# Vector-engine ordering at the start of the SSD side work, and the Vector engine's count of feed-forward pair bodies

A Trainium2 kernel in raw Bass, reviewed for correctness before it was run.

## The reference

~~~python
import math
import jax, jax.numpy as jnp
from jax import lax
import numpy as np
D_MODEL = 2048
BATCH = 1
SEQ = 256
DEPTH = 1
D_FF = 5504
SSD_D_INNER = 2048
SSD_HEAD_DIM = 64
SSD_HEADS = SSD_D_INNER // SSD_HEAD_DIM
SSD_GROUPS = 4
SSD_HEADS_PER_GROUP = SSD_HEADS // SSD_GROUPS
SSD_STATE = 128
SSD_CONV = 4
SSD_CHUNK = 128
SSD_CONV_DIM = SSD_D_INNER + 2 * SSD_GROUPS * SSD_STATE
S5_WIDTH = 1024
S5_GROUP_SIZE = 16
S5_GROUPS = S5_WIDTH // S5_GROUP_SIZE
S5_STATE = 64
OFF_XBC = SSD_D_INNER
OFF_DT = OFF_XBC + SSD_CONV_DIM
OFF_U = OFF_DT + SSD_HEADS
OFF_GATES = OFF_U + S5_WIDTH
IN_COLS = OFF_GATES + 2 * D_MODEL
N_ADA = 9
EPS = 1e-6
kernel_name = "hybrid_ssd_s5_gated_macaron_block"
def rms_norm(x, g):
    xf = x.astype(jnp.float32)
    y = xf * lax.rsqrt(jnp.mean(xf * xf, axis=-1, keepdims=True) + EPS)
    return (y * g.astype(jnp.float32)).astype(x.dtype)
def modulate(x, g, shift, scale):
    return rms_norm(x, g) * (1 + scale) + shift
def swiglu(h, w_in, w_out):
    a, b = jnp.split(h @ w_in, 2, axis=-1)
    return (jax.nn.silu(a) * b) @ w_out
def causal_depthwise_conv(x, w, b):
    k_w = w.shape[0]
    s = x.shape[1]
    xp = jnp.pad(x, ((0, 0), (k_w - 1, 0), (0, 0)))
    out = b
    for k in range(k_w):
        out = out + xp[:, k:k + s] * w[k]
    return out
def ssd_mixer(xbc, z, dt_raw, conv_w, conv_b, dt_bias, a_log, d_skip, norm_w):
    f32 = jnp.float32
    bsz, s, _ = xbc.shape
    nc = s // SSD_CHUNK
    G, R, P, N, L = SSD_GROUPS, SSD_HEADS_PER_GROUP, SSD_HEAD_DIM, SSD_STATE, SSD_CHUNK
    xbc = jax.nn.silu(causal_depthwise_conv(xbc, conv_w, conv_b)).astype(f32)
    xs, bm, cm = jnp.split(xbc, [SSD_D_INNER, SSD_D_INNER + G * N], axis=-1)
    xs = xs.reshape(bsz, nc, L, G, R, P)
    bm = bm.reshape(bsz, nc, L, G, N)
    cm = cm.reshape(bsz, nc, L, G, N)
    dt = jax.nn.softplus(dt_raw.astype(f32) + dt_bias.astype(f32)).reshape(bsz, nc, L, G, R)
    a = -jnp.exp(a_log.astype(f32)).reshape(G, R)
    xdt = xs * dt[..., None]
    da_cs = jnp.cumsum(jnp.moveaxis(dt * a, 2, -1), axis=-1)
    causal = jnp.tril(jnp.ones((L, L), dtype=bool))
    seg = da_cs[..., :, None] - da_cs[..., None, :]
    decay_ls = jnp.exp(jnp.where(causal, seg, -jnp.inf))
    cb = jnp.einsum('bclgn,bcsgn->bcgls', cm, bm)
    y_diag = jnp.einsum('bcgls,bcgrls,bcsgrp->bclgrp', cb, decay_ls, xdt)
    decay_to_end = jnp.exp(da_cs[..., -1:] - da_cs)
    states = jnp.einsum('bclgn,bcgrl,bclgrp->bcgrpn', bm, decay_to_end, xdt)
    chunk_decay = jnp.exp(da_cs[..., -1])
    def step(h, inp):
        st, dec = inp
        return dec[..., None, None] * h + st, h
    h0 = jnp.zeros((bsz, G, R, P, N), f32)
    _, prev = lax.scan(step, h0, (jnp.moveaxis(states, 1, 0), jnp.moveaxis(chunk_decay, 1, 0)))
    prev = jnp.moveaxis(prev, 0, 1)
    y_off = jnp.einsum('bclgn,bcgrpn,bcgrl->bclgrp', cm, prev, jnp.exp(da_cs))
    y = y_diag + y_off + d_skip.astype(f32).reshape(G, R)[:, :, None] * xs
    y = y.reshape(bsz, s, G, R * P)
    yz = y * jax.nn.silu(z.astype(f32)).reshape(bsz, s, G, R * P)
    yz = yz * lax.rsqrt(jnp.mean(yz * yz, axis=-1, keepdims=True) + EPS)
    return (yz.reshape(bsz, s, SSD_D_INNER) * norm_w.astype(f32)).astype(z.dtype)
def s5_mixer(u, lambda_re, lambda_im, b_re, b_im, c_re, c_im, d_skip, log_dt):
    f32 = jnp.float32
    bsz, s, _ = u.shape
    uf = u.astype(f32).reshape(bsz, s, S5_GROUPS, S5_GROUP_SIZE)
    dt = jnp.exp(log_dt.astype(f32))[:, None]
    lr = jnp.minimum(lambda_re.astype(f32), -1e-4)
    li = lambda_im.astype(f32)
    mag = jnp.exp(lr * dt)
    ar = mag * jnp.cos(li * dt)
    ai = mag * jnp.sin(li * dt)
    den = lr * lr + li * li
    nr = ar - 1.0
    kr = (nr * lr + ai * li) / den
    ki = (ai * lr - nr * li) / den
    br = b_re.astype(f32)
    bi = b_im.astype(f32)
    bbar_re = kr[..., None] * br - ki[..., None] * bi
    bbar_im = kr[..., None] * bi + ki[..., None] * br
    bu_re = jnp.einsum('bsgi,gpi->bsgp', uf, bbar_re)
    bu_im = jnp.einsum('bsgi,gpi->bsgp', uf, bbar_im)
    a_re = jnp.broadcast_to(ar, bu_re.shape)
    a_im = jnp.broadcast_to(ai, bu_im.shape)
    def combine(e1, e2):
        a1r, a1i, b1r, b1i = e1
        a2r, a2i, b2r, b2i = e2
        return (a2r * a1r - a2i * a1i,
                a2r * a1i + a2i * a1r,
                a2r * b1r - a2i * b1i + b2r,
                a2r * b1i + a2i * b1r + b2i)
    _, _, s_re, s_im = lax.associative_scan(combine, (a_re, a_im, bu_re, bu_im), axis=1)
    y = (jnp.einsum('bsgp,gip->bsgi', s_re, c_re.astype(f32))
         - jnp.einsum('bsgp,gip->bsgi', s_im, c_im.astype(f32))
         + d_skip.astype(f32) * uf)
    return y.reshape(bsz, s, S5_WIDTH).astype(u.dtype)
def setup_inputs(seed: int = 0) -> dict:
    key = jax.random.key(seed)
    ks = jax.random.split(key, 40)
    f32 = jnp.float32
    def nrm(k, shape, scale):
        return jax.random.normal(k, shape, f32) * scale
    dt_ssd = jnp.exp(jax.random.uniform(ks[11], (DEPTH, SSD_HEADS), f32, math.log(1e-3), math.log(1e-1)))
    lam_im = (jnp.pi * jnp.arange(S5_STATE, dtype=f32))[None, None, :] + nrm(ks[16], (DEPTH, S5_GROUPS, S5_STATE), 0.01)
    return {
        "x": nrm(ks[0], (BATCH, SEQ, D_MODEL), 1.0),
        "c": nrm(ks[1], (BATCH, D_MODEL), 1.0),
        "w_ada": nrm(ks[2], (DEPTH, D_MODEL, N_ADA * D_MODEL), D_MODEL ** -0.5),
        "b_ada": nrm(ks[3], (DEPTH, N_ADA * D_MODEL), 0.01),
        "norm_ffn1": 1.0 + nrm(ks[4], (DEPTH, D_MODEL), 0.02),
        "w_ffn1_in": nrm(ks[5], (DEPTH, D_MODEL, 2 * D_FF), D_MODEL ** -0.5),
        "w_ffn1_out": nrm(ks[6], (DEPTH, D_FF, D_MODEL), D_FF ** -0.5),
        "norm_mix": 1.0 + nrm(ks[7], (DEPTH, D_MODEL), 0.02),
        "w_in": nrm(ks[8], (DEPTH, D_MODEL, IN_COLS), D_MODEL ** -0.5),
        "conv_w": nrm(ks[9], (DEPTH, SSD_CONV, SSD_CONV_DIM), SSD_CONV ** -0.5),
        "conv_b": nrm(ks[10], (DEPTH, SSD_CONV_DIM), 0.01),
        "dt_bias": dt_ssd + jnp.log(-jnp.expm1(-dt_ssd)),
        "a_log": jnp.log(jax.random.uniform(ks[12], (DEPTH, SSD_HEADS), f32, 1.0, 16.0)),
        "d_ssd": 1.0 + nrm(ks[13], (DEPTH, SSD_HEADS), 0.02),
        "ssd_norm_w": 1.0 + nrm(ks[14], (DEPTH, SSD_D_INNER), 0.02),
        "w_a_proj": nrm(ks[15], (DEPTH, SSD_D_INNER, D_MODEL), SSD_D_INNER ** -0.5),
        "s5_lambda_re": -0.5 + nrm(ks[17], (DEPTH, S5_GROUPS, S5_STATE), 0.01),
        "s5_lambda_im": lam_im,
        "s5_b_re": nrm(ks[18], (DEPTH, S5_GROUPS, S5_STATE, S5_GROUP_SIZE), (2 * S5_GROUP_SIZE) ** -0.5),
        "s5_b_im": nrm(ks[19], (DEPTH, S5_GROUPS, S5_STATE, S5_GROUP_SIZE), (2 * S5_GROUP_SIZE) ** -0.5),
        "s5_c_re": nrm(ks[20], (DEPTH, S5_GROUPS, S5_GROUP_SIZE, S5_STATE), (2 * S5_STATE) ** -0.5),
        "s5_c_im": nrm(ks[21], (DEPTH, S5_GROUPS, S5_GROUP_SIZE, S5_STATE), (2 * S5_STATE) ** -0.5),
        "s5_d": nrm(ks[22], (DEPTH, S5_GROUPS, S5_GROUP_SIZE), 1.0),
        "s5_log_dt": jax.random.uniform(ks[23], (DEPTH, S5_GROUPS), f32, math.log(1e-3), math.log(1e-1)),
        "w_b_glu": nrm(ks[24], (DEPTH, S5_WIDTH, 2 * D_MODEL), S5_WIDTH ** -0.5),
        "w_out": nrm(ks[25], (DEPTH, D_MODEL, D_MODEL), D_MODEL ** -0.5),
        "norm_ffn2": 1.0 + nrm(ks[26], (DEPTH, D_MODEL), 0.02),
        "w_ffn2_in": nrm(ks[27], (DEPTH, D_MODEL, 2 * D_FF), D_MODEL ** -0.5),
        "w_ffn2_out": nrm(ks[28], (DEPTH, D_FF, D_MODEL), D_FF ** -0.5),
        "norm_final": 1.0 + nrm(ks[29], (D_MODEL,), 0.02),
    }
def reference(x, c, w_ada, b_ada, norm_ffn1, w_ffn1_in, w_ffn1_out, norm_mix, w_in,
              conv_w, conv_b, dt_bias, a_log, d_ssd, ssd_norm_w, w_a_proj,
              s5_lambda_re, s5_lambda_im, s5_b_re, s5_b_im, s5_c_re, s5_c_im, s5_d, s5_log_dt,
              w_b_glu, w_out, norm_ffn2, w_ffn2_in, w_ffn2_out, norm_final):
    c_act = jax.nn.silu(c)
    for l in range(DEPTH):
        mods = (c_act @ w_ada[l] + b_ada[l])[:, None, :]
        (sh1, sc1, g1, sh2, sc2, g2, sh3, sc3, g3) = jnp.split(mods, N_ADA, axis=-1)
        h = modulate(x, norm_ffn1[l], sh1, sc1)
        x = x + 0.5 * g1 * swiglu(h, w_ffn1_in[l], w_ffn1_out[l])
        h = modulate(x, norm_mix[l], sh2, sc2)
        proj = h @ w_in[l]
        z, xbc, dt_raw, u, gates = jnp.split(proj, [OFF_XBC, OFF_DT, OFF_U, OFF_GATES], axis=-1)
        gate_a, gate_b = jnp.split(gates, 2, axis=-1)
        y_a = ssd_mixer(xbc, z, dt_raw, conv_w[l], conv_b[l], dt_bias[l], a_log[l], d_ssd[l], ssd_norm_w[l])
        p_a = y_a @ w_a_proj[l]
        y_b = s5_mixer(u, s5_lambda_re[l], s5_lambda_im[l], s5_b_re[l], s5_b_im[l],
                       s5_c_re[l], s5_c_im[l], s5_d[l], s5_log_dt[l])
        glu_a, glu_g = jnp.split(jax.nn.gelu(y_b) @ w_b_glu[l], 2, axis=-1)
        p_b = glu_a * jax.nn.sigmoid(glu_g)
        merged = jax.nn.sigmoid(gate_a) * p_a + jax.nn.sigmoid(gate_b) * p_b
        x = x + g2 * (merged @ w_out[l])
        h = modulate(x, norm_ffn2[l], sh3, sc3)
        x = x + 0.5 * g3 * swiglu(h, w_ffn2_in[l], w_ffn2_out[l])
    return rms_norm(x, norm_final)
_drawn_inputs = setup_inputs
def setup_inputs(seed=0):
    import zlib
    import numpy as np
    out = dict(_drawn_inputs(seed))
    spreads = {}
    factors = {'b_ada': 4.291,
     'norm_ffn1': 6.513,
     'norm_mix': 20.365,
     'conv_b': 64.0,
     'd_ssd': 200.0,
     'ssd_norm_w': 181.449,
     's5_lambda_re': 64.0,
     's5_lambda_im': 37.272,
     's5_b_re': 49.416,
     's5_b_im': 58.712,
     's5_c_re': 53.776,
     's5_c_im': 57.12,
     's5_log_dt': 49.888,
     'norm_ffn2': 31.13,
     'norm_final': 21.848}
    for name, (base, spread) in spreads.items():
        noise = np.random.default_rng([zlib.crc32(name.encode()), seed]).standard_normal(out[name].shape)
        drawn = base * np.exp(spread * noise) if base else spread * noise
        out[name] = __import__('jax').numpy.asarray(drawn.astype(out[name].dtype))
    for name, factor in factors.items():
        out[name] = (out[name] * factor).astype(out[name].dtype)
    return out
~~~

## The kernel before

This version failed with a data race:

~~~text
RaceCondition: Single-core race (core 0)
WRITE(xdt_67) without proper synchronization with prior op READ(ub_59) which is DVE instruction #1134, but this WRITE is only synchronized with DVE instructions through #1131.
Prior Instruction I-6724 : DVE TensorTensor wait:S[y_hi]>=1 out=[dt.float32r@ybs_63_set+256:[[4096, 128], [512, 8], [1, 256]]] in=[dt.float32@ub_59_set:[[2048, 128], [1, 2048]], dt.float32@ybs_63_set:[[4096, 128], [512, 8], [1, 256]]] op=AluOpType.subtract  update:S[y_lo]++1
Current Instruction I-6733 : DVE TensorTensor wait:S[x_tokens]>=1 out=[dt.float32@xdt_67_set:[[1024, 128], [1, 512]]] in=[dt.float32@mps_set:[[2048, 128], [1, 512]], dt.float32@dtv_130_set:[[64, 128], [1, 8], [0, 64]]] op=AluOpType.mult 
~~~

Parts that the change does not touch are left out, as marked.

~~~python
from contextlib import ExitStack
from itertools import chain as in_turn
import concourse.bass as bass
from concourse import mybir
F32 = mybir.dt.float32
F32R = mybir.dt.float32r
ACT = mybir.ActivationFunctionType
ALU = mybir.AluOpType
P = 128
D = 2048
S = 256
FF = 5504
NT = D // P
FT = FF // P
HEADS, HD, GROUPS, NST = 32, 64, 4, 128
HPG = HEADS // GROUPS
CONVD = D + 2 * GROUPS * NST
CT = CONVD // P
KW = 4
OFF_XBC = D
OFF_DT = OFF_XBC + CONVD
OFF_U = OFF_DT + HEADS
U = 1024
UT = U // P
S5G, S5I, S5P = 64, 16, 64
ST = S5G * S5P // P
OFF_GATES = OFF_U + U
EPS = 1e-6
COLS = 512
RING = 4
SPLIT = 2
PRE = 5
PRE_CHUNKS = (0, 4, 1, 5, 2, 6, 3, 7)
FF1 = 20
TWO_PI = 6.283185307179586
PI_A, PI_B = 6.28125, 0.0019350051879882812
PI_C = TWO_PI - PI_A - PI_B
ROUND = 1.5 * 2.0 ** 23
PI_IN = 3.1415925
class Phase:
    def __init__(self, name, weight, col, k_tiles, bodies, evac, moving, ada=False, pair=0, row=0,
                 narrow=False, start=0, gate=None, last=False, side=False, q0=0, norm=None, early=False):
        self.name, self.weight, self.col, self.bodies, self.evac = name, weight, col, bodies, evac
        self.moving, self.ada, self.pair, self.row, self.narrow = moving, int(ada), pair, row, narrow
        self.start, self.gate, self.last, self.side, self.q0 = start, gate, last, side, q0
        self.norm, self.early = norm, early
# ... lines 47 to 68 left out
def plan():
    def ffn(n, gate):
        win, wout = f"w_ffn{n}_in", f"w_ffn{n}_out"
        ada = n == 1
        first = [Phase("in", win, 0, NT, 1, "pair", "h", False, pair=FF, early=True),
                 Phase("in", win, COLS, NT, FF1 // 4 - 1, "pair", "h", True, pair=FF, start=4)] if ada else [
            Phase("in", win, 0, NT, 4, "pair", "h", True, pair=FF),
            Phase("in", win, 4 * COLS, NT, FF1 // 4 - 4, "pair", "h", False, pair=FF, start=16)]
        steps = [("gemm", first[0])]
        steps += [("gemm", first[1])]
        steps += [("gemm", Phase("out", wout, 0, FF1, 2, "resid", "ff", ada, gate=gate))]
        steps += [("gemm", p) for p in (
            Phase("in", win, FF1 * P, NT, (FT - FF1) // 4, "pair", "h", ada, pair=FF),
            Phase("in", win, (FT - 3) * P, NT, 1, "pair", "h", False, pair=FF, start=FT - 3 - FF1, narrow=True),
            Phase("out", wout, 0, FT - FF1, 2, "resid", "ff", 2 * ada, gate=gate, row=FF1 * P, last=(n == 2),
                  norm=1 if n == 1 else 3))]
        return steps
    return (
        [("prologue", None)] + ffn(1, 0) + [("norm", 1)]
        + [("gemm", Phase("u", "w_in", OFF_U, NT, 1, "copy", "h", True, side="u")),
# ... lines 89 to 91 left out
           ("gemm", Phase("gate_b", "w_in", OFF_GATES + D, NT, 2, "sig_b", "h", True, side="ssd")),
           ("gemm", Phase("b_glu", "w_b_glu", 0, U // P, 4, "glu", "yb", False, pair=D, side="ssd")),
           ("gemm", Phase("gate_a", "w_in", OFF_GATES, NT, 2, "sig_a", "h", True, side="ssd", last=True)),
           ("ssd_end", None),
# ... lines 96 to 99 left out
class Run:
    def __init__(self):
        self.n = self.m = self.q = self.c = self.p = self.pt = 0
def build(nc, a):
    steps = plan()
    with ExitStack() as ctx:
        small_base = [0]
        arena = ctx.enter_context(nc.sbuf_tensor("arena", [P, 53120], F32))
# ... lines 108 to 122 left out
        K = 1024
# ... lines 124 to 128 left out
        R = 112 * K
        W = R + 48 * K
# ... lines 131 to 147 left out
        V = R + 34 * K
# ... lines 149 to 152 left out
        E = [at(f"E{c}", V + (16 + 4 * c) * K, [P, HPG, P]) for c in range(2)]
# ... lines 154 to 164 left out
        Z = R + 64 * K
# ... lines 166 to 175 left out
        T = R + 80 * K
# ... lines 177 to 220 left out
        x_kept = nc.dram_tensor("x_kept", (P, NT * S), F32, kind="Internal").ap()
        rot_kept = nc.dram_tensor("rot_kept", (UT, P, 2, 4, S), F32, kind="Internal").ap()
        gps = ctx.enter_context(nc.psum_tensor("gps", [P, 2, 4, S], F32))
        mps = ctx.enter_context(nc.psum_tensor("mps", [P, 4, 512], F32))
        C_IN, N_FFN1, N_MIX, N_FFN2, N_FIN, N_SSD, CONV_B, S5_D = (pv[:, 0, i:i + w] for i, w in (
            (0, 16), (16, 16), (32, 16), (48, 16), (64, 16), (80, 16), (96, 24), (120, 8)))
        CONV_W = pv[:, 1, 0:96]
        LAM_RE = pv[:, 1, 96:128]
        B_ADA = pv[:, 2:4, :].rearrange("p a b -> p (a b)")[:, 0:9 * NT]
        LAM_IM = pv[:, 3, 16:48]
        NORMS = [N_FFN1, N_MIX, N_FFN2]
        sems = {}
        def sem(name):
            if name not in sems:
                sems[name] = ctx.enter_context(nc.semaphore(name))
# ... lines 236 to 247 left out
        def _(sync):
# ... lines 249 to 259 left out
            for kind, ph in steps:
# ... lines 261 to 275 left out
                elif kind == "gemm":
                    w = a[ph.weight][0][ph.row:ph.row + sum(ph.chunks) * P, :].rearrange("(k p) n -> p k n", p=P)
                    per = len(ph.stream)
                    def body(i, narrow=False):
                        for pos, (what, g, s) in enumerate(ph.stream):
# ... lines 281 to 285 left out
                            dst = raw[:, pos % RING, 0:kc, :]
                            if ph.evac == "pair":
                                width = COLS - P if ph.narrow else COLS
                                parts = [(dst[:, :, 0:width],
                                          w[:, k0:k0 + kc, bass.ds(ph.col + i * COLS + g * ph.pair, width)])]
                            elif ph.pair:
                                width = COLS // 2
                                col = ph.col + (i * 2 + g) * (COLS // 2)
                                parts = [(dst[:, :, h * COLS // 2:h * COLS // 2 + width],
                                          w[:, k0:k0 + kc, bass.ds(col + h * ph.pair, width)]) for h in range(2)]
                            else:
                                parts = [(dst, w[:, k0:k0 + kc, bass.ds(ph.col + (i * 2 + g) * COLS, COLS)])]
# ... lines 298 to 441 left out
        def _(act):
# ... lines 443 to 513 left out
            def evacuate(ph, i, g, m_end, q):
# ... lines 515 to 520 left out
                out = gps[:, b, :, :]
                if ph.evac == "pair":
                    width = COLS - P if ph.narrow else COLS
                    blocks = width // P
# ... lines 525 to 528 left out
                    else:
                        act.wait_ge(sem("ff_turned"), r.pt + i + 1)
                        turned = mps[:, 0:2, :].rearrange("p a (b s) -> p (a b) s", b=2)
                        act.activation(ffs[:, bass.ds(ph.start + 4 * i, blocks), 0, :], turned[:, 0:blocks, :], ACT.Copy
                                       ).then_inc(sem("ff_hi"), 1)
                elif ph.evac == "conv":
                    for j in range(4):
# ... lines 536 to 559 left out
            def early(ph, following):
# ... lines 561 to 563 left out
                evacuate(ph, 0, 1, 8, 1)
                r.q = r.p = r.pt = 1
            def gemm(ph, following, side, after_norm):
                n0, m0 = starts[id(ph)]
# ... lines 568 to 608 left out
                r.q += ph.bodies
                r.p += {"pair": ph.bodies, "glu": 2 * ph.bodies}.get(ph.evac, 0)
                r.pt += ph.bodies * (ph.evac == "pair")
            def tile_hi(k, f):
                act.wait_ge(sem("h_ready"), NT * k + f + 1)
# ... lines 614 to 771 left out
        def _(dve):
# ... lines 773 to 812 left out
            for ph in weights:
                starts[id(ph)] = (n, m)
                n += len(ph.stream) * ph.bodies
                m += 2 * ph.slabs * ph.bodies
            def first_slab(ph, s):
                n0, m0 = starts[id(ph)]
                lo(n0 // RING, s, m0 + s, s)
            def first_two(ph, i=None, side=iter(()), between=None):
                n0, m0 = starts[id(ph)]
                per = len(ph.stream)
                for s in range(2):
                    if s == 1 and between is not None:
                        multiply(*between)
                    if i is None:
                        lo(n0 // RING, s, m0 + s, s)
                    else:
                        lo(n0 // RING + (i + 1) * (per // RING), s, m0 + (i + 1) * 2 * ph.slabs + s, s)
                    next(side, None)
            def multiply(ph, m_end, q):
                width = COLS - P if ph.narrow else COLS
                dve.wait_ge(slab_done, m_end)
                dve.wait_ge(psum_free(0), q)
                dve.tensor_tensor(gated[:, :, 0:width], half[:, :, 0:width],
                                  gps[:, 1, :, :].rearrange("p (c h) s -> p c (h s)", c=2)[:, :, 0:width], ALU.mult
                                  ).then_inc(psum_free(1), 1)
            later = []
            def taps(i, g, part):
                n = 2 * i + g
                dve.wait_ge(sem("conv_first"), 4 * n + 2 * part + 2)
                for op in range(2 * (KW - 1)):
                    lag, j = op // 2 + 1, 2 * part + op % 2
                    t = 4 * n + j
                    tap = CONV_W[:, CT * (KW - 1 - lag) + t:CT * (KW - 1 - lag) + t + 1]
                    dst = conv_tile(t)
                    if lag > 1:
                        dve.wait_ge(sem("conv_step"), 11 * n + 6 * part + op - 1)
                    ins = dve.scalar_tensor_tensor(out=dst[:, lag:S], in0=gps[:, g, j, 0:S - lag], scalar=tap,
                                                   in1=dst[:, lag:S], op0=ALU.mult, op1=ALU.add)
                    ins.then_inc(sem("conv_step") if op < 5 or not part else psum_free(g), 1)
            def evacuate(ph, i, g, m_end, q):
                b = g
                out = gps[:, b, :, :]
                if ph.evac == "pair":
                    blocks = (COLS - P if ph.narrow else COLS) // P
                    if g == 1:
                        dve.wait_ge(sem("ff_hi"), r.p + i + 1)
                        turned = mps[:, 0:2, :].rearrange("p a (b s) -> p (a b) s", b=2)
                        at_ = bass.ds(ph.start + 4 * i, blocks)
                        dve.tensor_tensor(ffs[:, at_, 1, :], turned[:, 0:blocks, :],
                                          ffs[:, at_, 0, :].bitcast(F32), ALU.subtract).then_inc(sem("prod_free"), 1)
                elif ph.evac == "resid":
                    ends = ph.norm is not None and 2 * i + g == 3
                    if ends:
                        dve.wait_ge(sem("half_done"), ph.norm)
                    else:
                        dve.wait_ge(slab_done, m_end)
                    gate = hg[:, ph.gate, :]
                    if ph.gate == 1 and i == 0 and g == 0:
                        dve.wait_ge(sem("x_back"), 16)
                    for j in range(4):
                        t = 8 * i + 4 * g + j
                        if ends and j == 2:
                            dve.wait_ge(slab_done, m_end)
                        xt = xT[:, bass.ds(t, 1), :].rearrange("p a s -> p (a s)")
                        ins = dve.scalar_tensor_tensor(out=xt, in0=out[:, j, :], scalar=gate[:, bass.ds(t, 1)],
                                                       in1=xt, op0=ALU.mult, op1=ALU.add)
                        if ends and j < 3:
                            ins.then_inc(sem("x_new"), 1)
                    ins.then_inc(psum_free(b), 1)
                    if ph.norm == 3:
                        if ends:
                            dve.wait_ge(sem("x_new"), 9)
                        dve.wait_ge(psum_free(b), q)
                        for j in range(4):
                            t = 8 * i + 4 * g + j
                            ins = dve.tensor_scalar(xg[:, t, :], xT[:, t, :], N_FIN[:, t:t + 1], None, ALU.mult)
                        ins.then_inc(sem("x_gained"), 1)
                elif ph.evac == "conv":
                    taps(i, g, 0)
                    later.append(lambda: taps(i, g, 1))
                elif ph.evac == "mul_a":
                    dve.wait_ge(slab_done, m_end)
                    n = 2 * i + g
                    four = slice(4 * n, 4 * n + 4)
                    g_t = ga[:, four, :]
                    dve.tensor_tensor(g_t, out, g_t, ALU.mult).then_inc(psum_free(b), 1)
                    dve.wait_ge(psum_free(b), q)
                    dve.tensor_tensor(g_t, g_t, gb(4 * n, 4), ALU.add).then_inc(sem("merged"), 1)
                    def merged_lo():
                        dve.wait_ge(sem("merged_hi"), n + 1)
                        dve.tensor_tensor(hs[:, four, 1, :], g_t, hs[:, four, 0, :].bitcast(F32), ALU.subtract
# ... lines 904 to 912 left out
            def gemm(ph, following, side, after_norm):
# ... lines 914 to 923 left out
                    dve.wait_ge(sem("ada_done"), r.c)
                def body(i, nxt):
                    for g in range(2):
                        for pos, (what, gg, s) in enumerate(ph.stream):
                            lap = n0 // RING + i * (per // RING) + pos // RING
                            first = gg == 1 and s < 2
                            mine = (gg == 0 and s >= 2 or first) if g == 0 else (gg == 1 and s >= 2)
                            if what == "ada":
                                if (pos < ph.stream.index(("w", 1, 2))) == (g == 0):
                                    if gg and not s:
                                        ada_end(r.c + i * ph.ada)
                                    ada_slab(lap, pos, r.c + i * ph.ada + gg, s, ph.back.get((what, gg, s), 0))
                            elif what == "w" and mine:
                                mp = gg * ph.slabs + s
                                if not (after_norm and isinstance(i, int) and i == 0 and gg == 0):
                                    lo(lap, pos, m0 + i * mper + mp, mp)
                                if later:
                                    later.pop()()
                                next(side, None)
                        if g == 1:
                            between = (ph, m0 + i * mper + 2 * ph.slabs, r.q + i + 1) if ph.evac == "pair" else None
                            if nxt == "loop":
                                first_two(ph, i, side, between)
                            elif nxt is not None and ph.norm is not None:
                                first_slab(nxt, 0)
                            elif nxt is not None:
                                first_two(nxt, side=side, between=between)
                            if ph.side and ph.last and i == ph.bodies - 1:
                                for _ in side:
                                    pass
                        evacuate(ph, i, g, m0 + i * mper + (g + 1) * ph.slabs, r.q + i + 1)
                    if ph.ada:
                        ada_end(r.c + i * ph.ada + ph.ada - 1)
                if ph.bodies > 1 and not ph.side and ph.norm is None and ph.evac != "mul_a":
                    if after_norm:
                        body(0, "loop")
                    with dve.Fori(1 if after_norm else 0, ph.bodies - 1) as i:
                        body(i, "loop")
                else:
                    for i in range(ph.bodies - 1):
                        body(i, "loop")
                body(ph.bodies - 1, following)
                r.q += ph.bodies
                r.c += ph.ada * ph.bodies
                r.p += {"pair": ph.bodies, "glu": 2 * ph.bodies}.get(ph.evac, 0)
            def gates(k):
                link(dve.tensor_scalar(hg[:, k, :], mods[:, 16 * (3 * k + 2):16 * (3 * k + 3)],
                                       1.0 if k == 1 else 0.5, None, ALU.mult))
            def tiles(k, t):
                def scaled(f):
                    dve.scalar_tensor_tensor(out=xw[:, f, :], in0=xT[:, f, :], scalar=gm[:, k, f:f + 1],
                                             in1=rs[:, :], op0=ALU.mult, op1=ALU.mult).then_inc(sem("h_ready"), 1)
                def low(f):
                    dve.wait_ge(sem("h_hi"), NT * k + f + 1)
                    dve.scalar_tensor_tensor(out=hs[:, f, 1, :], in0=xw[:, f, :],
                                             scalar=mods[:, 48 * k + f:48 * k + f + 1],
                                             in1=hs[:, f, 0, :].bitcast(F32), op0=ALU.add, op1=ALU.subtract
                                             ).then_inc(sem("h_lo"), 1)
                for f in range(4 * t, 4 * t + 4):
                    scaled(f)
                    if f % 4 >= 2:
                        low(f - 2)
                low(4 * t + 2)
                low(4 * t + 3)
            def s5_tables():
                def tt(o, x, y, op):
                    link(dve.tensor_tensor(o, x, y, op))
                def tsc(o, x, s1, op1, s2=None, op2=None):
                    if op2 is None:
                        link(dve.tensor_scalar(o, x, s1, None, op1))
                    else:
                        link(dve.tensor_scalar(o, x, s1, s2, op1, op2))
                v = [sp[:, j, :] for j in range(24)]
                (dt, ld, kk, th, la, tnh, sn, sh, cosv, em1, ang, nr, ai, den, _, _, lr, li, q, w, e0, e1,
                 tq, spare) = v
                kr, ki = kap[:, 0, :], kap[:, 1, :]
                dve.wait_ge(sem("heads_in"), 64)
                for half in range(2):
                    ins = dve.tensor_copy(ld[64 * half:64 * half + 64, :], ldt[64 * half:64 * half + 64, half:S5G:2])
                ins.then_inc(sem("s5_logdt"), 1)
                dve.wait_ge(sem("s5_logdt"), 1)
                dve.wait_ge(sem("vectors"), 1)
                tsc(lr, LAM_RE, -1e-4, ALU.min)
                dve.wait_ge(sem("s5_dt"), 1)
                tt(la, lr, dt, ALU.mult)
                tt(ang, LAM_IM, dt, ALU.mult)
                tsc(kk, ang, 1.0 / TWO_PI, ALU.mult, ROUND, ALU.add)
                tsc(kk, kk, -ROUND, ALU.add)
                for part in (PI_A, PI_B, PI_C):
                    tsc(th, kk, -part, ALU.mult)
                    tt(ang, ang, th, ALU.add)
# ... lines 1015 to 1034 left out
                li = LAM_IM
                tt(kr, nr, lr, ALU.mult)
                tt(q, ai, li, ALU.mult)
                tt(kr, kr, q, ALU.add)
                tt(kr, kr, den, ALU.mult)
                tt(ki, ai, lr, ALU.mult)
                tt(q, nr, li, ALU.mult)
                tt(ki, ki, q, ALU.subtract)
                tt(ki, ki, den, ALU.mult)
                dve.tensor_copy(tick[:, 2:3], ones[:, 0:1]).then_inc(sem("kappa_ready"), 1)
                yield
            def prologue():
                def chunk(q):
                    c = PRE_CHUNKS[q]
                    dve.wait_ge(sem("ada_sum"), q + 1)
                    dve.tensor_tensor(mods[:, 4 * c:4 * c + 4], mps[:, 3, 0:4], B_ADA[:, 4 * c:4 * c + 4], ALU.add
                                      ).then_inc(sem("ada_done"), 1)
                tables = s5_tables()
                next(tables)
                dve.wait_ge(sem("squares"), 2)
                link(dve.tensor_tensor(xw[:, 0:4, :], xw[:, 0:4, :], xw[:, 4:8, :], ALU.add))
                dve.wait_ge(sem("squares"), 4)
                link(dve.tensor_tensor(xw[:, 8:12, :], xw[:, 8:12, :], xw[:, 12:16, :], ALU.add))
                link(dve.tensor_tensor(xw[:, 0:4, :], xw[:, 0:4, :], xw[:, 8:12, :], ALU.add))
                dve.tensor_tensor(xw[:, 0:2, :], xw[:, 0:2, :], xw[:, 2:4, :], ALU.add
                                  ).then_inc(sem("squares_added"), 1)
                chunk(0)
                dve.wait_ge(sem("deviation"), 1)
                link(dve.reciprocal(rs[:, :], rs[:, :]))
                for q in range(1, 8):
                    chunk(q)
                    if q % 2:
                        p = q // 2
                        dve.wait_ge(sem("ada_done"), 2 * p + 2)
                        four = slice(4 * p, 4 * p + 4)
                        link(dve.tensor_scalar(gm[:, 0, four], mods[:, NT + 4 * p:NT + 4 * p + 4], 1.0, None, ALU.add))
                        link(dve.tensor_tensor(gm[:, 0, four], gm[:, 0, four], NORMS[0][:, four], ALU.mult))
                        tiles(0, p)
                    for n in {6: (5, 6), 7: (7,)}.get(q, (q - 1,)):
                        lo(n // RING, n, n, n)
                    if q == 1:
                        next(tables)
            def early(ph, following):
                first_two(following, between=(ph, 8, 1))
                evacuate(ph, 0, 1, 8, 1)
                r.q = r.p = 1
            def norm(k, following):
                dve.wait_ge(sem("ada_done"), r.c)
                for b in range(2):
                    dve.wait_ge(psum_free(b), r.q)
                link(dve.tensor_scalar(gm[:, k, :], mods[:, 16 * (3 * k + 1):16 * (3 * k + 2)], 1.0, None, ALU.add))
                link(dve.tensor_tensor(gm[:, k, :], gm[:, k, :], NORMS[k], ALU.mult))
                if k == 1:
                    dve.wait_ge(sem("s5_constants"), 1)
                dve.wait_ge(sem("deviation"), k + 1)
                link(dve.reciprocal(rs[:, :], rs[:, :]))
                for t in range(4):
                    tiles(k, t)
                    if t < 3:
                        first_slab(following, t + 1)
            def final():
                most = 3 * D // 4
                dve.wait_ge(sem("deviation"), 4)
                dve.reciprocal(rs_tok[:, :], rs_tok[:, :]).then_inc(sem("rs_tok"), 1)
                dve.wait_ge(sem("rs_tok"), 1)
                dve.wait_ge(sem("y_out"), 3)
                dve.tensor_scalar(xout[:, 0, 0:most], xout[:, 0, 0:most], rs_tok[:, 0:1], None, ALU.mult
                                  ).then_inc(sem("out_most0"), 1)
                dve.wait_ge(sem("y_turned"), 4)
                dve.tensor_scalar(xout[:, 0, most:D], mps[:, 0, :], rs_tok[:, 0:1], None, ALU.mult
                                  ).then_inc(sem("out_rest0"), 1)
            def per_head(v):
                return v.unsqueeze(2).broadcast_to([P, HPG, HD])
            def u_side():
                def blocks(k):
                    b = k % 2
                    if k >= 2:
                        dve.wait_ge(sem("s5_turned"), k - 1)
                    for j in range(2):
                        dve.tensor_tensor(blk[:, b, j, :].rearrange("p (j g i) -> p j g i", j=4, g=2),
                                          bbar[:, j, 4 * k:4 * k + 4, :].unsqueeze(2).broadcast_to([P, 4, 2, S5I]),
                                          maskb[:, :].unsqueeze(1).unsqueeze(3).broadcast_to([P, 4, 2, S5I]), ALU.mult)
                        ins = dve.tensor_tensor(blk[:, b, 2 + j, :].rearrange("p (g s) -> p g s", g=2),
                                                cnat[:, j, k:k + 1, :].broadcast_to([P, 2, S5P]),
                                                pairs[:, j, :].unsqueeze(2).broadcast_to([P, 2, S5P]), ALU.mult)
                    ins.then_inc(sem("s5_blocks"), 1)
                blocks(0)
                blocks(1)
                yield
                dve.wait_ge(sem("wdt_hi"), 1)
                dve.tensor_tensor(wdx[:, :, :, 1, :], wdt[:, :, :].unsqueeze(2).broadcast_to([P, NT, 2, HEADS]),
                                  wdx[:, :, :, 0, :].bitcast(F32), ALU.subtract).then_inc(sem("wdt_lo"), 1)
                for half in range(2):
                    dve.tensor_copy(dcol[64 * half:64 * half + 64, :], hb[64 * half:64 * half + 64, 2, half:HEADS:2])
                yield
                blocks(2)
                blocks(3)
                yield
                blocks(4)
                blocks(5)
                dve.wait_ge(sem("a_exp"), 1)
                link(dve.tensor_scalar(hb[:, 3, :], hb[:, 3, :], -1.0, None, ALU.mult))
                dve.wait_ge(sem("dt_raw"), 1)
                link(dve.tensor_tensor(dtb[:, :, :], mps[:, 2, S:S + 64].rearrange("p (c h) -> p c h", c=2),
                                       hb[:, 1, :].unsqueeze(1).broadcast_to([P, 2, HEADS]), ALU.add))
                link(dve.tensor_scalar(dta[:, :, :], dtb[:, :, :], -1.0, None, ALU.mult))
                link(dve.tensor_tensor(dta[:, :, :], dta[:, :, :], dtb[:, :, :], ALU.max))
                dve.tensor_scalar(da[:, :, :], dtb[:, :, :], 0.0, None, ALU.max).then_inc(sem("dt_abs"), 1)
                yield
                blocks(6)
                blocks(7)
                dve.wait_ge(sem("dt_exp"), 1)
                dve.tensor_scalar(dtb[:, :, :], dta[:, :, :], 1.0, None, ALU.add).then_inc(sem("dt_one_more"), 1)
                dve.wait_ge(sem("dt_one_more"), 1)
                link(dve.tensor_scalar(cs[:, :, :], dtb[:, :, :], -1.0, None, ALU.add))
                link(dve.tensor_tensor(cs[:, :, :], dta[:, :, :], cs[:, :, :], ALU.subtract))
                yield
                dve.wait_ge(sem("dt_ln"), 1)
                link(dve.reciprocal(wend[:, :, :], dtb[:, :, :]))
                link(dve.tensor_tensor(cs[:, :, :], cs[:, :, :], wend[:, :, :], ALU.mult))
                link(dve.tensor_tensor(dtv[:, :, :], dtv[:, :, :], cs[:, :, :], ALU.add))
                link(dve.tensor_tensor(dtv[:, :, :], dtv[:, :, :], da[:, :, :], ALU.add))
                dve.tensor_tensor(da[:, :, :], dtv[:, :, :], hb[:, 3, :].unsqueeze(1).broadcast_to([P, 2, HEADS]),
                                  ALU.mult).then_inc(sem("dt_a"), 1)
                yield
                dve.wait_ge(sem("dt_sums"), 1)
                two = [mps[:, 2, 64 * w:64 * w + 64].rearrange("p (c h) -> p c h", c=2) for w in (1, 2)]
                link(dve.tensor_copy(cs[:, :, :], two[0]))
                dve.tensor_tensor(wend[:, :, :], two[1], cs[:, :, :], ALU.subtract).then_inc(sem("wend_arg"), 1)
                yield
            def ssd():
                dve.wait_ge(sem("decays"), 1)
                for i in range(GROUPS):
                    one = i + 1
                    hsl = slice(HPG * i, HPG * i + HPG)
                    dve.wait_ge(sem("x_tokens"), one)
                    for c in range(2):
                        ins = dve.tensor_tensor(xdt[:, c, :].rearrange("p (h d) -> p h d", h=HPG),
                                                mps[:, c, :].rearrange("p (h d) -> p h d", h=HPG),
                                                per_head(dtv[:, c, hsl]), ALU.mult)
                    ins.then_inc(sem("x_dt"), 1)
                    dve.wait_ge(sem("b_tokens"), one)
                    dve.tensor_tensor(cbm[:, :, :], mps[:, 2, P:3 * P].rearrange("p (c l) -> p c l", c=2),
                                      tri[:, :].unsqueeze(1).broadcast_to([P, 2, P]), ALU.mult).then_inc(sem("cb_causal"), 1)
                    dve.wait_ge(sem("x_dt"), one)
                    dve.tensor_tensor(xde[:, :].rearrange("p (h d) -> p h d", h=HPG),
                                      xdt[:, 0, :].rearrange("p (h d) -> p h d", h=HPG),
                                      per_head(wend[:, 0, hsl]), ALU.mult).then_inc(sem("x_to_end"), 1)
                    yield
                    def seg(c):
                        dve.wait_ge(sem(f"seg{c}"), one)
                        for h in range(HPG):
                            ins = dve.tensor_scalar(E[c][:, h, :], mps[:, h // 4, P * (h % 4):P * (h % 4) + P],
                                                    cs[:, c, HPG * i + h:HPG * i + h + 1], 0.0,
                                                    ALU.subtract, ALU.min)
                        ins.then_inc(sem(f"seg_in{c}"), 1)
                    def decay(c):
                        dve.wait_ge(sem(f"seg_exp{c}"), one)
                        dve.wait_ge(sem("cb_causal"), one)
                        dve.tensor_tensor(E[c][:, :, :], E[c][:, :, :],
                                          cbm[:, c, :].unsqueeze(1).broadcast_to([P, HPG, P]), ALU.mult
                                          ).then_inc(sem(f"scores{c}"), 1)
                    seg(0)
                    yield
                    decay(0)
                    yield
                    dve.wait_ge(sem("y_off"), one)
                    dve.tensor_tensor(yof[:, :].rearrange("p (h d) -> p h d", h=HPG),
                                      mps[:, 3, :].rearrange("p (h d) -> p h d", h=HPG),
                                      per_head(ecs[:, 1, hsl]), ALU.mult).then_inc(sem("y_off_kept"), 1)
                    seg(1)
                    yield
                    decay(1)
                    yield
                    dve.wait_ge(sem("y_diag1"), one)
                    dve.wait_ge(sem("y_off_kept"), one)
                    dve.tensor_tensor(ytok[:, 1, :], mps[:, 3, :], yof[:, :], ALU.add).then_inc(sem("y_tok1"), 1)
                    yield
# ... lines 1213 to 1236 left out
            def s5():
# ... lines 1238 to 1240 left out
                for k in range(UT):
                    one = k + 1
                    C_, S_ = tab[:, k % 2, 0], tab[:, k % 2, 1]
# ... lines 1244 to 1300 left out
            def split():
                yield
                dve.wait_ge(sem("y_hi"), 1)
                dve.tensor_tensor(ybs[:, :, 1, :], ub[:, :, :], ybs[:, :, 0, :].bitcast(F32), ALU.subtract
                                  ).then_inc(sem("y_lo"), 1)
                yield
            todo = list(weights)
# ... lines 1308 to 1332 left out
        def _(pe):
# ... lines 1334 to 1445 left out
            def gemm(ph, n0, m0, side, after_norm):
                per, mper = len(ph.stream), 2 * ph.slabs
                moving = {"h": hs, "ff": ffs, "yb": ybs, "ya": ya}[ph.moving]
                if ph.evac == "pair" and not owed[0]:
                    ff_from[0] = r.p
                if ph.name == "b_glu":
                    pe.wait_ge(sem("y_lo"), 1)
                def slab_pair_by_tile(g, s, mp, k0):
                    for k in range(ph.chunks[s]):
# ... lines 1455 to 1507 left out
                def body(i):
                    head = isinstance(i, int) and i == 0
                    for g in range(2):
# ... lines 1511 to 1514 left out
                        for pos, (what, gg, s) in enumerate(ph.stream):
# ... lines 1516 to 1527 left out
                            if by_tile:
                                parts = (slab_pair_by_tile if ph.evac == "pair" else slab_plain_by_tile)(g, s, mp, k0)
                            else:
                                parts = slab_pair(g, s, mp, k0) if ph.evac == "pair" else slab_plain(g, s, mp, k0)
                            for j, ins in enumerate(parts):
                                if s == 0 and j == 0 and g == 0 and (not head or owed[0]):
                                    if ph.evac == "pair":
                                        turn(r.p + i - 1, r.q + i, owed[0] if head else 4)
                                    elif head:
                                        turn(r.p - 1, r.q, owed[0])
                                if ph.norm is not None and 2 * i + g == 3 and s == ph.slabs - 1 and j == 1:
                                    ins.then_inc(sem("half_done"), 1)
                                if ph.evac != "pair" and j < 3:
                                    next(side, None)
                            ins.then_inc(slab_done, 1)
# ... lines 1543 to 1552 left out
                start = 0
                if r.q == 0 or (ph.evac == "pair" and not owed[0]) or ph.moving == "ff":
                    body(0)
                    start = 1
# ... lines 1557 to 1567 left out
                owed[0] = 0
                if ph.evac == "pair":
                    owed[0] = 3 if ph.narrow else 4
                r.p += {"pair": ph.bodies, "glu": 2 * ph.bodies}.get(ph.evac, 0)
            def norm(k):
                sum_group(k, 3)
# ... lines 1574 to 1757 left out
_INS = ["x", "c", "w_ada", "b_ada", "norm_ffn1", "w_ffn1_in", "w_ffn1_out", "norm_mix", "w_in", "conv_w", "conv_b",
# ... lines 1759 to 1761 left out
def kernel(**inputs):
# ... lines 1763 to 1767 left out
    for name in _INS:
        v = np.ascontiguousarray(inputs[name])
        arrays[f"in_{name}_dram"] = v
        aps[name] = nc.dram_tensor(f"in_{name}_dram", v.shape, mybir.dt.from_np(v.dtype), kind="ExternalInput").ap()
    aps["out"] = nc.dram_tensor("out_dram", (1, S, D), F32, kind="ExternalOutput").ap()
# ... lines 1773 to 1776 left out
~~~

## The change

The Vector engine must finish splitting the S5 output into high and low parts before the SSD work reuses the S5 buffer. The SSD generator therefore waits on the split's own completion semaphore before its first write. The Vector engine also gets a separate count of feed-forward pair bodies, `r.pt`, matching the one the Scalar engine already keeps. Its waits on `ff_hi` then count only the increments that pair bodies make, while `r.p` goes on counting pair and GLU products together.

~~~diff
--- before.py
+++ after.py
@@ -854,9 +854,9 @@
                 out = gps[:, b, :, :]
                 if ph.evac == "pair":
                     blocks = (COLS - P if ph.narrow else COLS) // P
                     if g == 1:
-                        dve.wait_ge(sem("ff_hi"), r.p + i + 1)
+                        dve.wait_ge(sem("ff_hi"), r.pt + i + 1)
                         turned = mps[:, 0:2, :].rearrange("p a (b s) -> p (a b) s", b=2)
                         at_ = bass.ds(ph.start + 4 * i, blocks)
                         dve.tensor_tensor(ffs[:, at_, 1, :], turned[:, 0:blocks, :],
                                           ffs[:, at_, 0, :].bitcast(F32), ALU.subtract).then_inc(sem("prod_free"), 1)
@@ -965,8 +965,9 @@
                 body(ph.bodies - 1, following)
                 r.q += ph.bodies
                 r.c += ph.ada * ph.bodies
                 r.p += {"pair": ph.bodies, "glu": 2 * ph.bodies}.get(ph.evac, 0)
+                r.pt += ph.bodies * (ph.evac == "pair")
             def gates(k):
                 link(dve.tensor_scalar(hg[:, k, :], mods[:, 16 * (3 * k + 2):16 * (3 * k + 3)],
                                        1.0 if k == 1 else 0.5, None, ALU.mult))
             def tiles(k, t):
@@ -1076,9 +1077,9 @@
                         next(tables)
             def early(ph, following):
                 first_two(following, between=(ph, 8, 1))
                 evacuate(ph, 0, 1, 8, 1)
-                r.q = r.p = 1
+                r.q = r.p = r.pt = 1
             def norm(k, following):
                 dve.wait_ge(sem("ada_done"), r.c)
                 for b in range(2):
                     dve.wait_ge(psum_free(b), r.q)
@@ -1163,8 +1164,9 @@
                 dve.tensor_tensor(wend[:, :, :], two[1], cs[:, :, :], ALU.subtract).then_inc(sem("wend_arg"), 1)
                 yield
             def ssd():
                 dve.wait_ge(sem("decays"), 1)
+                dve.wait_ge(sem("y_lo"), 1)
                 for i in range(GROUPS):
                     one = i + 1
                     hsl = slice(HPG * i, HPG * i + HPG)
                     dve.wait_ge(sem("x_tokens"), one)
~~~

## The check

The check is the build for the chip, then a run in the instruction-level simulator with its race detector on. The run must end, and the outputs must be finite and agree with the reference within bounds. The ways it can end:

A. it passes
B. a data race: two accesses to the same memory (SBUF, PSUM or DRAM) that nothing orders, a PSUM bank conflict among them
C. a semaphore race: a wait that different increments can meet, or an increment or clear that is not ordered with a wait and can change what the wait sees
D. deadlock or hang: instructions wait on each other for ever, whether the build finds the cycle, the simulator stops, or the run times out
E. NaN or inf turns up in an output or on the way
F. wrong values: finite, but they differ from the reference by more than the check allows
G. a read of memory that was never written or still holds another tile's data, or an access out of bounds
H. the build refuses the kernel: no space, an operand or instruction that the hardware rules do not allow, or a check of the builder such as low-precision accumulation
I. the chip stops the program with an error

## The review, before the run

**Reported race, `ub` against `xdt`.** The reader is the subtract in `split()`, which ends in `.then_inc(sem("y_lo"), 1)`. The writer is the first multiply in `ssd()`. Both run on the Vector engine, and the detector asks for a semaphore even there. The new `dve.wait_ge(sem("y_lo"), 1)` stands before the group loop, so it covers both `c` writes and every later Vector write in `ssd()`. `y_lo` has one visible increment, so a target of 1 means that this subtract has completed.

**Could the new wait block its own producer?** It would if `ssd()` were first advanced before `split()` issued its subtract. The race report rules this out. The racing write is for group 0 (`x_tokens>=1`, `dtv` at offset 0), and `ssd()` has no yield between its opening waits and that write. The report lists the subtract as prior, so the new wait also follows it in the Vector stream. The subtract depends on `y_hi`, for which the Vector engine already had to wait at that point. No new cross-engine cycle appears.

**`ff_hi` counts.**
- The Scalar engine increments it once per pair body and waits `ff_turned` at `r.pt + i + 1`.
- FFN1 has 1 + 4 + 5 + 1 = 11 pair bodies. `r.p` and `r.pt` agree throughout, so FFN1 behaves as before.
- `b_glu` adds 2·4 = 8 to `r.p`, giving 19, and nothing to `r.pt`, which stays 11.
- The first FFN2 body now waits for 12, which is the Scalar engine's twelfth increment. The old target of 20 could not be met there, because the chain of turns stalls behind that wait.
- FFN2 has 4 + 1 + 5 + 1 = 11 bodies, so its targets are 12 to 22.

**Bookkeeping.** `Run.__init__` defines `pt`. `early` uses target 1 and then sets `pt` to 1. `gemm` adds to it only after all bodies, so Fori targets `r.pt + i + 1` advance by one per trip. The peeled first and last bodies use the same formula.

**`prod_free`.** The tensor engine still passes `r.p` to `turn` and keeps it in `ff_from`. That is right if GLU evacuation also increments `prod_free` twice per body. The `2 * ph.bodies` term says so, but the GLU branch is not shown.

**FFN2 progress.** The Vector engine calls `first_two` and `multiply` before it waits for `ff_hi`. The tensor engine therefore has its next slab and the product it must turn. FFN1 uses the same protocol, and the earlier run got past it.

**`gated` and `mps[:, 0:2]`.** A `gated` rewrite follows the previous `ff_hi` wait, which implies that the transposes have read it. The next turn waits on `prod_free`, which follows the Vector read of `turned`. The narrow body uses 384 columns and 3 blocks consistently.

**Shapes, numerics, memory.** The change touches no address, dtype or arithmetic. `x_new >= 9` still matches three increments at each of three norms.

**Least trusted place.** The arena overlays around `ub` deserve the least trust. The new wait protects Vector writes. A Scalar write of an SSD buffer that overlays `ub`, made after a tensor-engine semaphore alone, would not inherit `y_lo` unless the tensor engine had already waited for `y_lo` or for a later Vector increment. The address table and the Scalar half of SSD are left out. `xdt` is the first visible SSD write, and the visible consumers chain through `x_dt`, `x_to_end` and `seg_in`. The second doubt is that the earlier run stopped at the start of SSD, so `b_glu`, the SSD end and FFN2 have not been shown to run under these counters.

A 0.55, B 0.19, C 0.04, D 0.10, E 0.02, F 0.07, G 0.02, H 0.01, I 0.00

Forecast: A

## The result

The version passed the check. It also gave the right result on a Trainium2 chip.

## Why

**The reported pair.** The reader is the subtract in `split()`, which reads `ub` and ends in `.then_inc(sem("y_lo"), 1)`. The writer is the first multiply in `ssd()`, which writes `xdt` over the same arena bytes. The report says that this write was synchronised with Vector instructions only through #1131, while the read was #1134. The new `dve.wait_ge(sem("y_lo"), 1)` stands after the `decays` wait and before the group loop. It therefore covers both trips of `c` in group 0 and everything the Vector engine does later in `ssd()`.

The wait does not block its own producer. The report names the subtract as prior to the multiply, and `ssd()` has no `yield` between its opening waits and that multiply. The new wait therefore also comes after the subtract in the Vector stream. Placed so that it ran before the subtract was issued, the same wait would have stopped the Vector engine for ever (not run). Placed after the first multiply, it would have left the reported race (not run).

The wait in the tensor engine, `pe.wait_ge(sem("y_lo"), 1)` for `b_glu`, takes the same value. The one visible increment satisfies both waits.

**The `ff_hi` count.** The first feed-forward pass has 1 + 4 + 5 + 1 = 11 pair bodies, so `r.p` and `r.pt` are both 11 after it. `b_glu` has 4 bodies and adds `2 * ph.bodies`, which is 8, to `r.p` only. At the first pair body of the second pass the old target is 19 + 1 = 20 and the new one is 11 + 1 = 12. The Scalar engine increments `ff_hi` beside a wait on `r.pt + i + 1`, so 12 is the increment that belongs to this body.

The old target could not have been met. In code order, the Vector engine calls `first_two` for the next body, then reaches the `ff_hi` wait in `evacuate` with `g == 1`. Only afterwards does it call `lo` for the rest of the next body's slabs. If it stops at 20, the tensor engine gets only two split slabs of the next body. The product of that body is turned only in the body after it, so the thirteenth turn does not come and `ff_hi` stays at 12. The body of `lo` is left out, so this rests on the call order. The earlier version stopped at the race before that point, so the hang was not run.

**Bookkeeping.** `Run` starts `pt` at 0, `early` uses target 1 and then sets it to 1, and `gemm` adds `ph.bodies * (ph.evac == "pair")` after its bodies. Forgetting the line in `early` would have made every later target one too low (not run). The subtract could then have run before the Scalar engine wrote that body's high part.

**What the passing run decides.** The run ended, so the targets 12 to 22 are all reachable. The detector reported nothing, so the Scalar writes in the SSD phase that might overlay `ub` are ordered. The run also ended with no race and with values that agreed, so it shows no fault in the counts that the tensor engine still takes from `r.p`, in the calls of `turn` and in `ff_from`. The body of `turn` is left out, so that these counts are for `prod_free` is an inference.

**What is not settled.** No run has the new wait without the new count, or the reverse. The arena address table is left out, so which SSD buffers overlay `ub`, apart from `xdt`, is not known; the clean run shows only that the detector found no unordered accesses among them.

## On a chip

A simulator pass does not show that every ordering holds under the chip's own timing; the Trainium skill's "VectorE: DVE Perf Modes" measures stale same-engine reads after writes when no semaphore stands between, and says nothing measured of the write-after-read case here. For this version the right result on a Trainium2 chip is stated, and nothing shown tells how many runs that covers.

## The review in hindsight

The forecast was right. Two steps decided it. The first was reading the instruction order out of the race report: "The report lists the subtract as prior, so the new wait also follows it in the Vector stream." This closed the danger that the new wait could block its own producer. The second was counting the pair bodies: 11 after the first pass, then 12 against 20 at the first body of the second.

One step was thin. The review says the old target "could not be met there, because the chain of turns stalls behind that wait" without showing the chain. The order of `first_two`, `evacuate` and the later `lo` calls in the Vector `body` shows it: only two slabs of the next body are split before the wait.

The review left three things open: Scalar writes over `ub`, the phases that the earlier run had not reached, and whether `r.p` is still the right count for `prod_free`. They hung on lines left out or on code not yet run, and the passing run found no fault in any of them.

## What to carry to other kernels

When a wait is added between two generators on one engine, for an increment that the same engine makes, check that the increment is issued earlier in that engine's stream than the wait. A race report that names prior and current instruction, both on one engine, gives the order of those two in that engine's stream; it carries over to the wait if no `yield` lies between the wait and the current instruction. When one running counter serves several kinds of work, compare its value at each wait with the number of increments that semaphore really receives, above all after a phase that adds to the counter but not to the semaphore. A failure that stops a run early can hide later ones, so count the phases that have not yet run.
